# A change to a kernel

A Trainium2 kernel in raw Bass. Each change is traced through the code before it is run; then its result is given, and at the end why.

## The inputs

From the reference program:

~~~python
D_MODEL = 1024
BATCH = 1
SEQ = 256
DEPTH = 2
N_A_LAYERS = DEPTH // 2
N_B_LAYERS = DEPTH - N_A_LAYERS
POOL_WINDOWS = (2, 4, 8, 16)
N_POOL_GROUPS = len(POOL_WINDOWS)
POOL_GROUP = D_MODEL // N_POOL_GROUPS
HEAD_DIM = 64
N_HEADS = D_MODEL // HEAD_DIM
MOBA_BLOCK = 256
MOBA_TOPK = 3
Q_BLOCK = 128
NUM_BUCKETS = 32
MAX_DISTANCE = 128
D_FF = -(-8 * D_MODEL // (3 * 256)) * 256
EPS = 1e-6
DEPTH_2 = 1
F32 = jnp.float32
RMS_EPS = 1e-6
N_ATTN_HEADS = 8
ATTN_HEAD_DIM = 64
ATTN_W = N_ATTN_HEADS * ATTN_HEAD_DIM
IDX_HEADS = 16
IDX_DIM = 32
IDX_Q = IDX_HEADS * IDX_DIM
TOPK_MAX = 256
Q_BLOCK_2 = 64
N_BUCKETS = 32
RWKV_HEADS = 8
RWKV_HEAD = 64
RWKV_W = RWKV_HEADS * RWKV_HEAD
DECAY_LORA = 64
ICLR_LORA = 64
GATE_LORA = 128
RWKV_IN = 3 * RWKV_W + DECAY_LORA + ICLR_LORA + GATE_LORA
GN_EPS = 64e-5
RWKV_START = 3 * ATTN_W + IDX_Q + IDX_DIM + IDX_HEADS
N_IN = RWKV_START + RWKV_IN + 2 * D_MODEL
N_EXPERTS = 64
N_GROUPS = 8
TOPK_GROUPS = 4
MOE_TOPK = 8
def setup_inputs(seed=0):
    out = dict(first_inputs(seed))
    for name, value in second_inputs(seed + 1).items():
        if name != "x":
            out[name + "_2"] = value
    return out
def setup_inputs(seed=0):
    import zlib
    import numpy as np
    out = dict(_drawn_inputs(seed))
    spreads = {}
    factors = {'norm1_g_2': 2.681,
     'k_k_2': 47.576,
     'k_a_2': 4.667,
     'lnx_g_2': 30.829,
     'lnx_b_2': 23.595,
     'final_g_2': 7.565,
     'norm2_g_2': 4.289}
    for name, (base, spread) in spreads.items():
        noise = np.random.default_rng([zlib.crc32(name.encode()), seed]).standard_normal(out[name].shape)
        drawn = base * np.exp(spread * noise) if base else spread * noise
        out[name] = jnp.asarray(drawn.astype(out[name].dtype))
    for name, factor in factors.items():
        out[name] = (out[name] * factor).astype(out[name].dtype)
    return out
~~~

## The kernel

This version passes the check below. Parts that the changes do not touch are left out, as marked.

~~~python
import math
from contextlib import ExitStack
import numpy as np
import concourse.bass as bass
from concourse import mybir
F32 = mybir.dt.float32
BF16 = mybir.dt.bfloat16
F32R = mybir.dt.float32r
I32 = mybir.dt.int32
ALU = mybir.AluOpType
ACT = mybir.ActivationFunctionType
AX_XYZ = mybir.AxisListType.XYZ
AX_X = mybir.AxisListType.X
P = 128
T = 256
TB = T // P
D = 1024
KC = D // P
# ... lines 19 to 116 left out
def build(nc, xT, vec, consts, selector, inv_count, pool_w, ws, rel, lora, router, router_bias, experts, final_row, out):
# ... lines 118 to 120 left out
    with ExitStack() as ctx:
# ... lines 122 to 128 left out
        scr = sb("scr", [P, 14600])
# ... lines 130 to 134 left out
        rt = sb("rt", [P, T])
        rinv = sb("rinv", [P, T])
        small = sb("small", [P, 64])
        mod = sb("mod", [P, 48])
        scale1 = sb("scale1", [P, KC])
# ... lines 140 to 142 left out
        B = [banks[:, i, :] for i in range(8)]
        def view(lo, *dims, base=scr):
            n = int(np.prod(dims))
            v = base[:, lo:lo + n]
            if len(dims) == 2:
                return v.rearrange("p (a b) -> p a b", a=dims[0])
            if len(dims) == 3:
                return v.rearrange("p (a b c) -> p a b c", a=dims[0], b=dims[1])
            return v
# ... lines 152 to 161 left out
        eps, gn_eps, eps_squared = small[:, 0:1], small[:, 1:2], small[:, 36:37]
        h = view(0, KC, T)
        sq = view(2048, KC, T)
        hp, pw_b, pw_c = view(4352, KC, PAD + T), view(6528, KC, PAD + T), view(8704, KC, PAD + T)
        icnt, poolw = view(10880, 4, T), view(11904, 4, 2, T)
        sig_f, gated, act_f = view(4352, 2, T), view(4864, 2, T), view(5376, 2, T)
        h_hi = rounded("h_hi", scr_at + 4 * 5888, KC * T).rearrange("p (c t) -> p c t", c=KC)
        h_lo = rounded("h_lo", scr_at, KC * T).rearrange("p (c t) -> p c t", c=KC)
        up_r = view(2048, T)
# ... lines 171 to 173 left out
        act_lo = [rounded(f"act_lo{q}", scr_at + 4 * (4096 + T * q), T) for q in range(1)] + [rounded("act_lo1", scr_at + 4 * 5632, T)]
        slot_lo = [rounded(f"slot_lo{q}", ring_at + 4 * SLOT * q, SLOT) for q in range(RING)]
        hq = sq
        ex, pts = [view(at, 2, 384) for at in (2048, 2816, 4352)], view(3584, 2, 384)
        nmax, rsum, rrec1, rrec2 = (small[:, lo:lo + 8].rearrange("p (b h s) -> p b h s", b=2, h=2) for lo in (2, 10, 40, 20))
        q1, k1, v1, bias1 = view(4352, KC, T), view(6400, KC, T), view(8448, TB, D), view(10496, HEADS_1, T)
        kv_hi = rounded("kv_hi", scr_at + 4 * 4352, KC * T).rearrange("p (c t) -> p c t", c=KC)
        kv_lo = rounded("kv_lo", scr_at, KC * T).rearrange("p (c t) -> p c t", c=KC)
        hq_hi = slot_lo[PLACE[S_KVQ + 1]][:, 0:KC * T].rearrange("p (c t) -> p c t", c=KC)
        hq_lo = rounded("hq_lo", scr_at + 4 * 2048, KC * T).rearrange("p (c t) -> p c t", c=KC)
        v_hi = [rounded(f"v_hi{q}", scr_at + 4 * at, 2 * TILE) for q, at in enumerate((6400, 10496))]
        v_lo = [rounded(f"v_lo{g}", ring_at + 4 * (SLOT * PLACE[S_KVQ] + 2 * TILE * g), 2 * TILE) for g in range(KC // 2)]
        kq_hi = [slot_lo[PLACE[S_KVQ]][:, q * TILE:(q + 1) * TILE] for q in range(3)]
        o1_hi = rounded("o1_hi", scr_at, KC * T).rearrange("p (c t) -> p c t", c=KC)
        o1_lo = rounded("o1_lo", scr_at + 4 * 10496, KC * T).rearrange("p (c t) -> p c t", c=KC)
        wo_hi = [rounded(f"wo_hi{dc}", scr_at + 4 * at, TILE) for dc, at in enumerate((12544, 2048, 13568, 8448, 12544, 9472, 13568, 8448))]
        csil, csig = small[:, 20:28], small[:, 28:36]
        modrow = view(4352, 3, 512)
        line_sb, sel_sb = view(13952, 2 * T), view(0, 2 * T)
        both_norms, squared = view(9984, KC, P), small[:, 40:48]
        q2, k2, v2, iqT = view(2048, AC, T), view(3072, AC, T), view(4096, TB, ATTN_W), view(5120, AC, T)
        ikr, iw = view(6144, T), view(6400, TB, IDX_HEADS)
        zr = view(6432, ZR, T + 1)
        sig_a, sig_r = view(10032, KC, T), view(12080, KC, T)
        o2, rw = view(0, AC, T), view(1024, AC, T)
        in_hi = slot_lo[4][:, 0:KC * T].rearrange("p (c t) -> p c t", c=KC)
        in_lo = kv_lo
        win_hi = [rounded(f"win_hi{q}", scr_at + 4 * (10032 + TILE * q), TILE) for q in range(4)]
        v2_cols = rounded("v2_hi", scr_at + 4 * 10032, 4 * TILE)
        v2_hi = v2_cols.rearrange("p (t c m) -> p t c m", t=4, c=KC)
        v2_lo_cols = rounded("v2_lo", ring_at + 4 * (SLOT * PLACE[S_WIN + 6] + 2 * TILE), 4 * TILE)
        v2_lo = v2_lo_cols.rearrange("p (t c m) -> p t c m", t=4, c=KC)
        win_late = [slot_lo[4][:, 2 * TILE:], rounded("win_late1", scr_at + 4 * 5120, TILE)]
        win_late += [rounded(f"win_late{q}", ring_at + 4 * (5 * SLOT + 8704 + TILE * (q - 2)), TILE) for q in (2, 3)]
        def spare(lo, *dims):
            return view(5 * SLOT + lo, *dims, base=ring)
        bias2, mask2 = spare(4608, HEADS_2, T), spare(11776, 384)
        relu_i, iwT = view(2048, 8, T), view(4096, T)
        work, top8 = view(14128, 384), view(14512, 2, 8)
# ... lines 213 to 219 left out
        m_ak, m_rb, m_rk, inv = (view(2048 + 1024 * i, NCH * AC, CH) for i in range(4))
        f0 = view(2048, AC, T)
        gn_root, gn_inverse, gn_rows = small[:, 2:18], small[:, 20:36], view(2048, 2 * AC * TB, HEAD)
        inv_t, xm = view(6432, NCH * AC, CH), view(7456, NCH * AC, CH)
        gst, rhs_u, u_sb = view(8480, 2, AC, CH), view(8992, AC, CH), view(9248, AC, CH)
        keep = small[:, 20:34]
        power, power_before, chunk_mask = view(6432, AC, T), view(7456, AC, T), rinv[:]
        p_end = small[:, 40:56].rearrange("p (a b) -> p a b", a=AC)
# ... lines 228 to 239 left out
        score_e, choice, grp8, gsum, gtop, gwork, cwork, sel_e, den = (
            view(6432, TB, EXPERTS), view(6560, TB, EXPERTS), view(6688, TB, GROUPS, 8), view(6816, TB, GROUPS), view(6832, TB, 8),
            view(6848, TB, GROUPS), view(6864, TB, EXPERTS), view(6992, TB, EXPERTS), view(7120, TB))
        mask_e, rank_e, dense_e = view(7122, TB, EXPERTS), view(7250, TB, EXPERTS), view(7378, TB, EXPERTS)
        routerw, rbias = view(12080, KC, EXPERTS), view(12592, EXPERTS)
        beyond, flag = small[:, 58:59], small[:, 59:60].bitcast(I32)
# ... lines 246 to 251 left out
        dense_t = view(4 * SLOT + 2048, T, base=ring)
        gathered_h = [view(7506, KC, OCTET * CAP), view(5 * SLOT, KC, OCTET * CAP, base=ring)]
# ... lines 254 to 258 left out
        slot_gate = [small[:, 56 + q:57 + q] for q in range(2)]
        sig_p, gated_p, act_p, act_pt = view(4352, T), view(4608, T), view(4864, T), view(5120, 2, P)
        out_hi = rounded("out_hi", scr_at + 4 * 5376, D)
        out_lo = rounded("out_lo", scr_at + 4 * 12632, D)
        sig_s, act_s, score_t = [rt[:], view(4352, T)], [rinv[:], view(4608, T)], view(7506, T)
        wb = view(5 * SLOT, UNITS, T, base=ring)
        weighted = view(9728, 2, T)
        x_tok = x[:].rearrange("p c t -> p (c t)").rearrange("p (a d) -> p a d", a=TB)
        z, gate_all, final_all, squares = view(0, TB, D), view(7506, D), view(8530, D), view(9554, TB, D)
        sums, root, inverse = small[:, 40:44].rearrange("p (a b) -> p a b", a=TB), small[:, 44:46], small[:, 46:48]
# ... lines 269 to 271 left out
        sq_ready, ss_ready, rt_ready, h_ready, x_ready = (sem(s) for s in ("sq_ready", "ss_ready", "rt_ready", "h_ready", "x_ready"))
        ones_ready, pe_step, line_copied, line_stored, bias_loaded = (sem(s) for s in ("ones_ready", "pe_step", "line_copied", "line_stored", "bias_loaded"))
        pool_d, pool_y = sem("pool_d"), sem("pool_y")
        gu_ready, gr_ready, sig_ready, act_ready = (sem(s) for s in ("gu_ready", "gr_ready", "sig_ready", "act_ready"))
# ... lines 276 to 297 left out
        br_ready, mixed_ready, both_ready = sem("br_ready"), sem("mixed_ready"), sem("both_ready")
# ... lines 299 to 310 left out
        h_hi_ready, h_lo_ready = sem("h_hi_ready"), sem("h_lo_ready")
# ... lines 312 to 326 left out
            return engine.tensor_tensor(blocks(dst), blocks(src), blocks(tile_masks("levels_t", CH * n)), ALU.mult)
        INV_SET = 4
        def adds_done(n, half, transposed):
            if n == len(LEVELS) - 1:
                return INV_SET + 4 * n + half + 1
            return INV_SET + 4 * n + 2 * half + 1 + transposed
        INV_DONE = adds_done(len(LEVELS) - 1, 1, True)
        M_AK, M_RB = 2 * len(LEVELS) + 1, 2 * len(LEVELS) + 2
        def four_heads(b0):
            return banks[:, b0:b0 + 2, 0:2 * CH].rearrange("p a (b t) -> p a b t", t=CH)
        def by_bank(a):
            return a.rearrange("p (a b) t -> p a b t", a=2)
        def by_parity(a):
            return a.rearrange("p (x i) t -> p i x t", i=2)
        def tile_masks(name, lo=0, n=NCH * AC):
# ... lines 342 to 347 stand in the diff
        KV_PARTS, HQ_PARTS, O1_PARTS, IN_PARTS = KC, 2 * KC, 3 * KC, 5 * KC
        O2_PARTS, RW_PARTS, MIXED_PARTS = 6 * KC, 6 * KC + AC, 7 * KC
        mod_products = B[4][:, 0:48].rearrange("p (j t q) -> p j q t", j=3, t=4)
        mod_rows = slice(0, 3 * 32 + 1)
        PROJ_BANKS = [B[4], B[5], B[7]]
        U_V1, U_K1, U_Q1 = 0, 8, 16
        U_Z = 24
        BR_GROUP = 48
        W_IW, W_IK, W_ZR, W_V, W_Q, W_GATE = 0, 5, 6, 20, 24, 32
        def win_hi_of(i):
            if W_V <= i < W_Q:
                return v2_cols[:, (i - W_V) * TILE:(i - W_V + 1) * TILE]
            return (win_hi if i < W_Q else win_late)[i % 4]
        def win_lo_of(i):
            if W_V <= i < W_Q:
                return v2_lo_cols[:, (i - W_V) * TILE:(i - W_V + 1) * TILE]
            place, cols = win_tile(i)
            return slot_lo[place][:, cols]
        def win_tile(i):
            return PLACE[S_WIN + i // 3], slice(i % 3 * TILE, (i % 3 + 1) * TILE)
        IW_AT, IDX_AT, LO_AT, LORA_AT, DECAY_AT, KK_AT, KK_SQRT_AT, EXP_AT, BONUS_AT = 3, (8, 11, 14, 17), 16, 18, 20, 30, 31, 32, 35
        V_PAIRS = KC // 2
        KQ_TILES = 2 * KC
        WO_ORDER = (0, 2, 1, 3, 5, 4, 6, 7)
        ADA_ORDER = (0, 1, 2, 5, 6, 7, 8, 9, 10, 3, 4, 11, 12, 13, 14, 15)
        def wo_part(dc):
            return V_PAIRS + KQ_TILES + WO_ORDER.index(dc)
        def wo_slot(dc):
            return PLACE[S_O + dc // 3], slice(dc % 3 * TILE, (dc % 3 + 1) * TILE)
        def load_toeplitz(eng, dst, first, heads, signal):
            for a in range(P // SHIFTS):
                start = first * SHIFTS * 2 * T + P - 1 - SHIFTS * a
                src = bass.AP(bias_line.tensor, start, [[2 * T - 1, SHIFTS], [SHIFTS * 2 * T, heads], [1, T]])
                eng.dma_start(dst[SHIFTS * a:SHIFTS * (a + 1)], src).then_inc(signal, 16)
        @block.sync
        def _(sp):
            sp.dma_start(sel_sb[0:BUCKETS + 1, :], selector).then_inc(sel_loaded, 16)
            sp.dma_start(relw[:], rel).then_inc(sel_loaded, 16)
            sp.dma_start(x[:], xT).then_inc(x_loaded, 16)
# ... lines 387 to 407 left out
            for n in range(57, N_SLOTS):
                if n == S_WIN + 10:
# ... lines 410 to 413 left out
                    with nc.allow_non_contiguous_dma(reason="one column a chunk"):
                        sp.dma_start(gate_row.rearrange("a (c p) -> p (a c)", p=P), mod[:, 40:48]).then_inc(rows_loaded, 16)
# ... lines 416 to 457 left out
        def _(pool):
# ... lines 459 to 461 left out
            def second_part(n, dst, src, hi):
                pool.wait_ge(win_w_hi, n + 1)
                nc.gpsimd.tensor_tensor(dst, src, hi.bitcast(F32), ALU.subtract).then_inc(win_w_lo, 1)
# ... lines 465 to 473 left out
            pool.wait_ge(h_hi_ready, (O2_PARTS + AC) // 2)
            nc.gpsimd.tensor_tensor(o2_lo, o2.rearrange("p a t -> p (a t)"), o2_hi.bitcast(F32), ALU.subtract).then_inc(h_lo_ready, AC)
# ... lines 476 to 505 left out
        def _(pe):
            def wait_slot(n):
                pe.wait_ge(landed[PLACE[n]], 16 * LOADS[n])
            def norm_sum(k, bank=B[6], weights=lambda c: ones[:]):
# ... lines 510 to 513 left out
                mm.then_inc(ss_ready, 1)
# ... lines 515 to 531 left out
            def ffn(base, k, done):
                clear_y()
                with pe.Fori(0, 2) as i:
                    for s in range(RING + 1):
                        if s < RING:
                            w, lo, bank = gu_hi[s % 2], slot_lo[PLACE[base + s]], B[4 + s % 2]
                            pe.wait_ge(gu_lo_ready, RING * i + (done + s + 1))
                            for half in range(2):
                                for c in range(KC):
                                    part = slice(half * TILE + c * P, half * TILE + (c + 1) * P)
                                    if s == 0 and half == 0:
                                        pe.wait_ge(h_lo_ready, H_PARTS[k] + c + 1)
# ... lines 544 to 556 left out
            def attention(heads, n0, qT, kT, v, ex, pts, o_banks, o_free, between=None, tail=None):
# ... lines 558 to 586 left out
                for j in range(pairs + 2):
                    if j + 1 < pairs:
                        scores(j + 1)
                    if tail is not None and j >= pairs:
# ... lines 591 to 593 left out
                    if between is not None and j < pairs:
# ... lines 595 to 624 left out
            def proj_three(u, stationary, moving, ready=None, n=T):
# ... lines 626 to 628 left out
                for c in range(KC):
                    if ready is not None:
                        pe.wait_ge(h_lo_ready, ready + c + 1)
# ... lines 632 to 656 left out
            def out_products(dc, c0, c1):
# ... lines 658 to 660 left out
                for c in range(c0, c1):
                    w = slice(c * P, (c + 1) * P)
                    if dc in (0, 2):
                        pe.wait_ge(h_lo_ready, O1_PARTS + c + 1)
# ... lines 665 to 673 left out
            attention(HEADS_1, 0, q1, k1, v1, ex, pts, B[4:5], lambda n: pe.wait_ge(h_lo_ready, O1_PARTS + n), between=two_modulations, tail=out_tail)
# ... lines 675 to 689 left out
            norm_sum(4, B[7], lambda c: both_norms[:, c, :])
# ... lines 691 to 709 left out
            for i in range(48):
                if i == IW_AT:
# ... lines 712 to 715 left out
                if i in IDX_AT:
                    pe.wait_ge(proj_used, U_Z + W_IK + 1)
                    indexer(IDX_AT.index(i))
                if i == LORA_AT:
# ... lines 720 to 724 left out
                if i == KK_AT:
# ... lines 726 to 728 left out
                if i == BONUS_AT:
# ... lines 730 to 732 left out
                if W_V <= i < W_Q:
# ... lines 734 to 736 left out
                    proj_three(u, lambda c: (in_hi[:, c, tokens], in_lo[:, c, tokens]), lambda c: (v2_hi[:, tiles, c, :], v2_lo[:, tiles, c, :]))
# ... lines 738 to 744 left out
                proj_three(u, lambda c: (w_hi[:, c * P:(c + 1) * P], w_lo[:, c * P:(c + 1) * P]), lambda c: (in_hi[:, c, :], in_lo[:, c, :]),
                           IN_PARTS if i == 0 else None)
# ... lines 747 to 880 left out
            pe.wait_ge(h_lo_ready, O2_PARTS + AC)
# ... lines 882 to 897 left out
            pe.wait_ge(h_lo_ready, RW_PARTS + AC)
            for k in range(4, 8):
                branch_products(k, rw_hi, rw_lo)
            for dc in range(KC):
                w_hi, w_lo = branch_tile(8 + dc)
                for c in range(KC):
                    if dc == 0:
                        pe.wait_ge(h_lo_ready, MIXED_PARTS + c + 1)
# ... lines 906 to 917 left out
            for c in range(KC):
                pe.wait_ge(h_ready, H_BASE[6] + c + 1)
# ... lines 920 to 1042 left out
        def _(act):
            def load_table(func):
                nc.scalar.activation(small[:, 60:61], eps, func)
            def norm_squares(k, weight=None, before_last=None):
                if k:
                    load_table(ACT.Sqrt)
                for g in range(4):
                    if before_last is not None and g == 3:
                        before_last()
                    if k == 0:
                        act.wait_ge(x_loaded, 16)
                    else:
                        act.wait_ge(x_ready, X_BASE[k] + g + 1)
                    if weight is not None:
                        nc.scalar.activation(h_hi[:, 2 * g, :], x[:, 2 * g, :], ACT.Copy, scale=vcol(weight, 2 * g))
                        nc.scalar.activation(h_hi[:, 2 * g + 1, :], x[:, 2 * g + 1, :], ACT.Copy, scale=vcol(weight, 2 * g + 1)).then_inc(h_hi_ready, 1)
                    nc.scalar.activation(sq[:, 2 * g:2 * g + 2, :], x[:, 2 * g:2 * g + 2, :], ACT.Square).then_inc(sq_ready, 1)
                act.wait_ge(ss_ready, k + 1)
                bank, floor = (B[7], eps_squared) if k == 4 else (B[6], eps)
                nc.scalar.activation(rt[:], bank[:, 0:T], ACT.Sqrt, scale=1.0 / D, bias=floor).then_inc(rt_ready, 1)
                if k in (1, 3, 6):
                    load_table(ACT.Sigmoid)
            def ffn_start(base):
                act.wait_ge(landed[PLACE[base]], 16 * LOADS[base])
                nc.scalar.activation(gu_hi[0], slot(base)[:, 0:2 * TILE], ACT.Copy).then_inc(gu_hi_ready, 1)
            def ffn(base, done):
                def first_part(dst, s, lo, hi, signal):
                    nc.scalar.activation(dst, slot(base + s)[:, lo:hi], ACT.Copy).then_inc(signal, 1)
# ... lines 1071 to 1082 left out
            def evacuate(u, dst, n=T, func=ACT.Copy):
                act.wait_ge(proj_ready, u + 1)
                nc.scalar.activation(dst, PROJ_BANKS[u % 3][:, 0:n], func).then_inc(proj_used, 1)
            def attention(heads, n0, oT, ex, pts, o_banks, meanwhile=None):
                pairs = heads // 2
                for j in range(pairs + 2):
                    if j < pairs:
                        act.wait_ge(max_ready, n0 + j + 1)
                        for p in range(2):
                            for b, cols in ((0, slice(0, T)), (1, slice(T, T + P))):
                                e = ex[j % len(ex)][:, p, cols]
                                ins = nc.scalar.activation(e, e, ACT.Exp, bias=nmax[:, j % 2, b, p:p + 1], accum_out=rsum[:, j % 2, b, p:p + 1])
                        ins.then_inc(exp_ready, 1)
                    if meanwhile is not None:
                        meanwhile(j)
                    if j >= 2:
                        a = j - 2
                        act.wait_ge(o_ready, n0 + a + 1)
                        nc.scalar.activation(oT[:, a, :], o_banks[a % len(o_banks)][:, 0:T], ACT.Copy).then_inc(o_copied, 1)
                    if 1 <= j <= pairs:
                        act.wait_ge(pt_ready, n0 + j)
                        nc.scalar.activation(pts, banks[:, 2:4, 0:384], ACT.Copy).then_inc(pts_ready, 1)
# ... lines 1105 to 1107 left out
            nc.scalar.activation(line_sb[0:HEADS_1 + HEADS_2, :], B[7][0:HEADS_1 + HEADS_2, :], ACT.Copy).then_inc(line_copied, 1)
            norm_squares(0)
            act.wait_ge(pool_d, 4)
            ffn_start(S_FFN1)
            norm_squares(1, "norm_ffn0")
# ... lines 1113 to 1115 left out
            def first_parts(dst, t0, nt):
# ... lines 1117 to 1120 left out
                nc.scalar.activation(dst, ring[:, lo:lo + nt * TILE], ACT.Copy).then_inc(kvq_w_hi, 1)
            first_parts(v_hi[0], 0, 2)
            norm_squares(2)
            for c in range(0, KC, 2):
                act.wait_ge(h_ready, H_BASE[2] + c + 2)
                nc.scalar.activation(kv_hi[:, c:c + 2, :], h[:, c:c + 2, :], ACT.Copy).then_inc(h_hi_ready, 1)
# ... lines 1127 to 1129 left out
            for g in range(V_PAIRS):
# ... lines 1131 to 1134 left out
                if g == V_PAIRS - 2:
                    keys_queries_parts(0)
                    keys_queries_parts(1)
                    act.wait_ge(h_ready, H_BASE[2] + 2 * KC)
                    for c in range(0, KC, 2):
                        nc.scalar.activation(hq_hi[:, c:c + 2, :], hq[:, c:c + 2, :], ACT.Copy).then_inc(h_hi_ready, 1)
# ... lines 1141 to 1144 left out
            def out_part(dc):
                act.wait_ge(landed[wo_slot(dc)[0]], 16 * LOADS[S_O + dc // 3])
                nc.scalar.activation(wo_hi[dc], slot(S_O + dc // 3)[:, wo_slot(dc)[1]], ACT.Copy).then_inc(kvq_w_hi, 1)
# ... lines 1148 to 1151 left out
                if j == HEADS_1 // 2 + 1:
                    out_part(1)
            attention(HEADS_1, 0, o1_hi, ex, pts, B[4:5], out_parts_meanwhile)
            act.sem_inc(h_hi_ready, KC // 2)
            out_part(3)
            act.wait_ge(w_used, S_O)
            nc.scalar.activation(modrow[mod_rows, :, :], banks[mod_rows, 5:8, :], ACT.Copy).then_inc(mod_copied, 1)
            out_part(5)
            act.wait_ge(res_ready, 1)
            out_part(4)
            act.wait_ge(res_ready, 2)
            out_part(6)
            out_part(7)
            def gate_up_part():
                act.wait_ge(res_ready, 4)
                ffn_start(S_FFN2)
# ... lines 1168 to 1184 stand in the diff
            dsts += [zr[:, c, 1:] for c in ZR_ORDER] + [None] * 4
            dsts += [q2[:, c, :] for c in range(AC)] + [k2[:, c, :] for c in range(AC)]
            dsts += [d[:, c, :] for d in (sig_a, sig_r) for c in range(KC)]
            def indexer(n):
                nk = (n // 2 + 1) * P
                act.wait_ge(idx_ready, n + 1)
                if n:
                    act.wait_ge(relu_used, n)
                for r in range(4):
                    src = B[r].rearrange("p (a t) -> p a t", a=2)[:, :, 0:nk]
                    mm = nc.scalar.activation(relu_i[:, 2 * r:2 * r + 2, 0:nk], src, ACT.Relu)
                mm.then_inc(relu_ready, 1)
            u = U_Z
            for i, d in enumerate(dsts):
                if i + 3 < 48:
                    tile_part(i + 3)
                if i in IDX_AT:
                    indexer(IDX_AT.index(i))
                if i == LO_AT:
# ... lines 1204 to 1206 left out
                if i == DECAY_AT:
                    act.wait_ge(lora_out, 1)
                    for c in range(AC):
                        mm = nc.scalar.activation(b1[:, c, :], B[c // 2][:, c % 2 * T:c % 2 * T + T], ACT.Sigmoid, bias=vcol("decay_w0", c))
                    mm.then_inc(decay_ready, 1)
                    act.wait_ge(lora_out, 2)
                    for c in range(AC):
                        mm = nc.scalar.activation(b5[:, c, :], B[2 + c // 2][:, c % 2 * T:c % 2 * T + T], ACT.Sigmoid, bias=vcol("iclr_a0", c))
                    mm.then_inc(iclr_ready, 1)
                if i == KK_SQRT_AT:
# ... lines 1217 to 1223 left out
                if i == EXP_AT:
                    act.wait_ge(decay_ready, DECAY_SUMS)
                    nc.scalar.activation(power, b1, ACT.Exp, scale=-math.exp(-0.5))
                    nc.scalar.activation(power_before[:, :, 1:], b1[:, :, 0:T - 1], ACT.Exp, scale=-math.exp(-0.5)).then_inc(act_step, 1)
                    act.wait_ge(act_step, 1)
                    nc.scalar.activation(b1, b1, ACT.Exp, scale=math.exp(-0.5)).then_inc(decay_ready, 1)
                if i == W_Q:
                    act.wait_ge(relu_used, 4)
                if W_ZR <= i < W_V:
                    c = ZR_ORDER[i - W_ZR]
                    act.wait_ge(proj_ready, u + 1)
                    nc.scalar.activation(zs[:, c, :], PROJ_BANKS[u % 3][:, 0:T], ACT.Copy, scale=keep[:, c:c + 1])
                    nc.scalar.activation(d, PROJ_BANKS[u % 3][:, 0:T], ACT.Copy, scale=vcol("tshift_mu", c)).then_inc(proj_used, 1)
                else:
                    evacuate(u, d, func=ACT.Copy if i < W_GATE else ACT.Sigmoid)
# ... lines 1239 to 1241 left out
            nc.scalar.activation(b6, banks[:, 6:8, :].rearrange("p a (b t) -> p (a b) t", b=2), ACT.Copy)
# ... lines 1243 to 1245 left out
            for n, dst in enumerate((vt, bt, kt)):
                act.wait_ge(turned, n + 1)
                nc.scalar.activation(dst, pair_bank(2 * n), ACT.Copy).then_inc(turned_used, 1)
            def branch_part(k):
                first_part(BR_HI[k], S_BR + k // 3, k % 3 * TILE, (k % 3 + 1) * TILE)
            nc.scalar.activation(o2_hi, o2.rearrange("p a t -> p (a t)"), ACT.Copy).then_inc(h_hi_ready, AC // 2)
            branch_part(0)
            load_table(ACT.Sqrt)
            for n, (dst, b0) in enumerate(((m_ak, 4), (m_rb, 6))):
                act.wait_ge(pair_ready, n + 4)
                nc.scalar.activation(dst, pair_bank(b0), ACT.Copy).then_inc(turned_used, 1)
            for n in range(len(LEVELS)):
                for half in range(2):
                    act.wait_ge(level_x, 2 * n + half + 1)
                    nc.scalar.activation(level_half(xm, half), x_banks(half), ACT.Copy).then_inc(x_copied, 1)
# ... lines 1261 to 1264 left out
            for c in range(NCH):
                act.wait_ge(rhs_ready, c + 1)
                nc.scalar.activation(by_bank(rhs_u), four_heads(0), ACT.Copy).then_inc(rhs_copied, 1)
# ... lines 1268 to 1270 left out
                nc.scalar.activation(by_bank(u_sb), four_heads(2), ACT.Copy).then_inc(u_copied, 1)
                act.wait_ge(y_ready, c + 1)
                nc.scalar.activation(by_parity(b1[:, :, c * CH:(c + 1) * CH]), four_heads(6), ACT.Copy).then_inc(y_copied, 1)
# ... lines 1274 to 1278 left out
            nc.scalar.activation(gn_root, B[5][:, 0:2 * AC * TB], ACT.Sqrt, scale=1.0 / HEAD, bias=gn_eps).then_inc(roots_ready, 1)
# ... lines 1280 to 1283 left out
            nc.scalar.activation(rw_hi, rw_sum, ACT.Copy).then_inc(h_hi_ready, AC // 2)
# ... lines 1285 to 1287 left out
            for b in range(4):
                act.wait_ge(mixed_ready, b + 1)
                nc.scalar.activation(mixed_hi[:, 2 * b:2 * b + 2, :], branch_bank(b), ACT.Copy).then_inc(h_hi_ready, 1)
# ... lines 1291 to 1295 left out
            norm_squares(6)
            act.wait_ge(logits_ready, 1)
            nc.scalar.activation(score_t[0:EXPERTS, :], B[0][0:EXPERTS, 0:T], ACT.Sigmoid).then_inc(scores_ready, 1)
            act.wait_ge(h_ready, H_BASE[6] + KC)
            for q in (3, 0, 1, 2):
                act.wait_ge(tok_turned, X_TURNS)
                nc.scalar.activation(x_tok[:, q % 2, q // 2 * 512:(q // 2 + 1) * 512], B[(1, 2, 3, 7)[q]], ACT.Copy).then_inc(tok_hi_ready, 1)
            for b in range(4):
                act.wait_ge(tok_turned, X_TURNS + b + 1)
                nc.scalar.activation(tok_hi[:, b // 2, b % 2 * 512:(b % 2 + 1) * 512], B[4 + b], ACT.Copy).then_inc(tok_hi_ready, 1)
# ... lines 1306 to 1309 left out
            nc.scalar.activation(dense_t[0:EXPERTS, :], B[5][0:EXPERTS, 0:T], ACT.Copy).then_inc(gates_copied, 1)
            def copy_gathered(buf, step, bank):
                nc.scalar.activation(gathered_h[buf][:, step, :], bank, ACT.Copy).then_inc(gather_copied, 1)
# ... lines 1313 to 1315 left out
            def octet(i, o, last=False):
                def count(each, more=0):
                    return 2 * each * i + (each * o + more)
                for k in range(4):
# ... lines 1320 to 1322 left out
                    nc.scalar.activation(spread[k % 2].rearrange("p (a t) -> p a t", a=TB), B[6].rearrange("p (a m) -> p a m", a=TB)[:, :, 0:P], ACT.Copy).then_inc(spread_ready, 1)
# ... lines 1324 to 1327 left out
                    nc.scalar.activation(act_pt, B[7][:, 0:2 * P].rearrange("p (f s) -> p f s", f=2), ACT.Copy).then_inc(pair_act_t, 1)
# ... lines 1329 to 1331 left out
                    for half in range(2):
                        act.wait_ge(pair_down, count(8, 2 * k + half + 1))
                        nc.scalar.activation(out_hi[:, half * 512:(half + 1) * 512], B[6 + half], ACT.Copy).then_inc(pair_hi, 1)
# ... lines 1335 to 1353 left out
            for tb in range(TB):
                act.wait_ge(ss_ready, 7 + tb + 1)
                nc.scalar.activation(root[:, tb:tb + 1], inverse[:, tb:tb + 1], ACT.Sqrt, scale=1.0 / D, bias=eps).then_inc(rt_ready, 1)
        @block.vector
        def _(dve):
            steps = [0]
            def then(ins):
                steps[0] += 1
                ins.then_inc(dve_step, 1)
                dve.wait_ge(dve_step, steps[0])
            def norm_scale(k, weight, dst):
                dve.wait_ge(rt_ready, k + 1)
                then(nc.vector.reciprocal(rinv[:], rt[:]))
                for c in range(KC):
                    nc.vector.scalar_tensor_tensor(dst(c), x[:, c, :], weight(c), rinv[:], ALU.mult, ALU.mult).then_inc(h_ready, 1)
            def ffn(base, done, k, weight, start, columns=None, meanwhile=None):
                def second_part(hi, s, lo, to, signal):
                    nc.vector.tensor_tensor(slot_lo[PLACE[base + s]][:, lo:to], slot(base + s)[:, lo:to], hi.bitcast(F32), ALU.subtract).then_inc(signal, 1)
# ... lines 1372 to 1374 left out
                def h_lo_pair(b):
                    dve.wait_ge(h_hi_ready, H_PARTS[k] // 2 + b + 1)
                    for c in (2 * b, 2 * b + 1):
                        nc.vector.scalar_tensor_tensor(h_lo[:, c, :], x[:, c, :], vcol(weight, c), h_hi[:, c, :].bitcast(F32), ALU.mult, ALU.subtract).then_inc(h_lo_ready, 1)
                start(lambda: split_gate_up(0, 0), h_lo_pair)
                dve.wait_ge(rt_ready, k + 1)
                then(nc.vector.reciprocal(rinv[:], rt[:]))
                if columns is not None:
                    columns()
                act_raw = act_f[:, 0, :]
                with dve.Fori(0, 2) as i:
                    for s in range(RING):
# ... lines 1387 to 1399 left out
                        nc.vector.tensor_tensor(act_lo[a], act_raw, act_hi[a].bitcast(F32), ALU.subtract).then_inc(act_ready, 1)
# ... lines 1401 to 1405 left out
                if meanwhile is not None:
                    meanwhile()
                dve.wait_ge(w_used, base + FFN_CHUNKS)
                for b in range(4):
                    xb = x[:, 2 * b:2 * b + 2, :]
                    nc.vector.tensor_tensor(xb, B[b].rearrange("p (a t) -> p a t", a=2), xb, ALU.add).then_inc(x_ready, 1)
            def attention(heads, n0, bias, extra, ex, rrec, o_part=None):
                late, early, buffers = slice(0, T), slice(T, T + P), len(ex)
                for j in range(heads // 2 + 1):
                    if j < heads // 2:
# ... lines 1416 to 1419 left out
                        nc.vector.scalar_tensor_tensor(e[:, :, late], banks[:, 0:2, late], HEAD ** -0.5, bias[:, two_heads, :], ALU.mult, ALU.add)
                        m = nc.vector.scalar_tensor_tensor(e[:, :, early], banks[:, 0:2, early], HEAD ** -0.5, bias[:, two_heads, P:T], ALU.mult, ALU.add)
                        m.then_inc(s_used, 1)
                        dve.wait_ge(s_used, n0 + j + 1)
                        if extra is not None:
                            then(nc.vector.tensor_tensor(e, e, extra.unsqueeze(1).broadcast_to([P, 2, 384]), ALU.add))
                        nc.vector.tensor_reduce(nmax[:, j % 2, 0, :], e[:, :, late], AX_X, ALU.max, negate=True)
                        nc.vector.tensor_reduce(nmax[:, j % 2, 1, :], e[:, :, early], AX_X, ALU.max, negate=True).then_inc(max_ready, 1)
                    if j >= 1:
                        a = (j - 1) % 2
                        dve.wait_ge(exp_ready, n0 + j)
                        then(nc.vector.reciprocal(rrec[:, a], rsum[:, a]))
# ... lines 1432 to 1436 left out
                    if o_part is not None and j >= 3:
                        o_part(j - 3)
            def attention_residual(b):
                dve.wait_ge(res_ready, b + 1)
                xb = x[:, 2 * b:2 * b + 2, :]
                nc.vector.tensor_tensor(xb, B[b].rearrange("p (a t) -> p a t", a=2), xb, ALU.add).then_inc(x_ready, 1)
# ... lines 1443 to 1450 left out
            dve.wait_ge(h_ready, KC)
            W = PAD + T
            then(nc.vector.tensor_tensor(pw_b[:, :, 1:W], hp[:, :, 1:W], hp[:, :, 0:W - 1], ALU.add))
            then(nc.vector.tensor_tensor(pw_c[:, 2:, 3:W], pw_b[:, 2:, 3:W], pw_b[:, 2:, 1:W - 2], ALU.add))
            then(nc.vector.tensor_tensor(pw_b[:, 4:, 7:W], pw_c[:, 4:, 7:W], pw_c[:, 4:, 3:W - 4], ALU.add))
            then(nc.vector.tensor_tensor(pw_c[:, 6:, 15:W], pw_b[:, 6:, 15:W], pw_b[:, 6:, 7:W - 8], ALU.add))
            dve.wait_ge(pool_loaded, 32)
            for g in range(4):
# ... lines 1459 to 1461 left out
                nc.vector.tensor_tensor(hg, hg, hp[:, 2 * g:2 * g + 2, PAD:], ALU.subtract).then_inc(pool_d, 1)
            def pool_residual(g):
                dve.wait_ge(pool_y, g + 1)
                for e in range(2):
                    c = 2 * g + e
                    last = nc.vector.scalar_tensor_tensor(x[:, c, :], B[g][:, e * T:(e + 1) * T], vcol("pool_scale", c), x[:, c, :], ALU.mult, ALU.add)
                last.then_inc(x_ready, 1)
            def second_part(n, dst, hi, at):
                dve.wait_ge(kvq_w_hi, n + 1)
                lo = SLOT * PLACE[S_KVQ] + at
                nc.vector.tensor_tensor(dst, ring[:, lo:lo + dst.shape[-1]], hi.bitcast(F32), ALU.subtract).then_inc(kvq_w_lo, 1)
# ... lines 1473 to 1491 left out
            dve.wait_ge(rt_ready, 3)
            then(nc.vector.reciprocal(rinv[:], rt[:]))
            for c in range(0, KC + 4, 2):
                if c < KC:
                    for n in (c, c + 1):
                        nc.vector.scalar_tensor_tensor(h[:, n, :], x[:, n, :], vcol("kv_norm", n), rinv[:], ALU.mult, ALU.mult).then_inc(h_ready, 1)
                if c >= 4:
                    n = c - 4
                    dve.wait_ge(h_hi_ready, (KV_PARTS + n) // 2 + 1)
                    nc.vector.tensor_tensor(kv_lo[:, n:n + 2, :], h[:, n:n + 2, :], kv_hi[:, n:n + 2, :].bitcast(F32), ALU.subtract).then_inc(h_lo_ready, 2)
            value_parts(1)
            for c in range(KC):
                nc.vector.scalar_tensor_tensor(hq[:, c, :], x[:, c, :], vcol("norm_mixer1", c), rinv[:], ALU.mult, ALU.mult).then_inc(h_ready, 1)
# ... lines 1505 to 1508 left out
            for c in range(0, KC, 2):
                dve.wait_ge(h_hi_ready, (HQ_PARTS + c) // 2 + 1)
                nc.vector.tensor_tensor(hq_lo[:, c:c + 2, :], hq[:, c:c + 2, :], hq_hi[:, c:c + 2, :].bitcast(F32), ALU.subtract).then_inc(h_lo_ready, 2)
# ... lines 1512 to 1514 left out
            def o_part(a):
                dve.wait_ge(o_copied, a + 1)
                nc.vector.tensor_tensor(o1_lo[:, a, :], B[4][:, 0:T], o1_hi[:, a, :].bitcast(F32), ALU.subtract).then_inc(h_lo_ready, 1)
            def out_part(dc):
                dve.wait_ge(kvq_w_hi, wo_part(dc) + 1)
                place, cols = wo_slot(dc)
                nc.vector.tensor_tensor(slot_lo[place][:, cols], slot(S_O + dc // 3)[:, cols], wo_hi[dc].bitcast(F32), ALU.subtract).then_inc(kvq_w_lo, 1)
# ... lines 1522 to 1529 left out
            def second_start(split, h_lo_pair):
# ... lines 1531 to 1539 left out
                dve.wait_ge(mod_turned, 1)
                by_row = lambda a: a.rearrange("p (j q t) -> p j q t", j=3, q=4)
                nc.vector.tensor_tensor(by_row(mod[:]), mod_products, by_row(vecs[:, VEC["ada_b"][0]:VEC["ada_b"][1]]), ALU.add).then_inc(mod_ready, 1)
                split()
                h_lo_pair(3)
            def modulation_columns():
                dve.wait_ge(mod_ready, 1)
                for dst, col, g in ((scale1, 8, "norm1_g"), (scale2, 32, "norm2_g")):
                    last = nc.vector.scalar_tensor_tensor(dst[:], mod[:, col:col + 8], 1.0, vecs[:, VEC[g][0]:VEC[g][1]], ALU.add, ALU.mult)
                then(last)
            def both_norms_weights():
                final = vecs[:, VEC["final_norm"][0]:VEC["final_norm"][1]]
                nc.vector.tensor_scalar(keep, vecs[:, VEC["tshift_mu"][0]:VEC["tshift_mu"][1]], -1.0, 1.0, ALU.mult, ALU.add)
                then(nc.vector.tensor_tensor(squared, final, final, ALU.mult))
                then(nc.vector.tensor_scalar(squared, squared, EPS, None, ALU.add))
                then(nc.vector.tensor_tensor(scale1[:], scale1[:], final, ALU.mult))
# ... lines 1556 to 1562 stand in the diff
                    if c < KC:
                        nc.vector.scalar_tensor_tensor(h[:, c, :], x[:, c, :], scale[:, c:c + 1], rinv[:], ALU.mult, ALU.mult).then_inc(dve_step, 1)
# ... lines 1565 to 1578 stand in the diff
            causal = cst("causal")
            parts = {1: slice(0, T), 0: slice(T, T + P)}
            then(nc.vector.memset(zr[:, :, 0:1], 0.0))
            dve.wait_ge(rt_ready, 6)
            then(nc.vector.reciprocal(rinv[:], rt[:]))
            for c in range(KC):
                last = nc.vector.scalar_tensor_tensor(x[:, c, :], x[:, c, :], vcol("final_norm", c), rinv[:], ALU.mult, ALU.mult)
            then(last)
            then(nc.vector.memset(chunk_mask, 1.0))
            then(nc.vector.memset(chunk_mask.rearrange("p (c t) -> p c t", t=CH)[:, :, 0:1], 0.0))
            def token_shift(lo, hi):
                dve.wait_ge(proj_used, U_Z + W_ZR + (ZR_ORDER.index(hi - 1) + 1))
                nc.vector.tensor_tensor(zs[:, lo:hi, :], zs[:, lo:hi, :], zr[:, lo:hi, 0:T], ALU.add).then_inc(shifted, hi - lo)
            for n in range(4):
                qb, cp = n // 2, n % 2
                nk = (qb + 1) * P
                dve.wait_ge(relu_ready, n + 1)
                for r in range(4):
                    for cc in range(2):
                        head = (2 * cp + cc) * 4 + r
                        acc, rl, w = work[:, parts[qb]], relu_i[:, 2 * r + cc, 0:nk], iw[:, qb, head:head + 1]
                        prev = causal[:, parts[qb]] if cp == 0 and r == 0 and cc == 0 else acc
                        then(nc.vector.scalar_tensor_tensor(acc, rl, w, prev, ALU.mult, ALU.add))
# ... lines 1602 to 1604 left out
            def top_keys(rounds):
                for it in range(rounds):
                    for qb in range(2):
                        last = nc.vector.max(top8[:, qb, :], work[:, parts[qb]])
                    then(last)
                    for qb in range(2):
                        last = nc.vector.match_replace(work[:, parts[qb]], top8[:, qb, :], work[:, parts[qb]], TAKEN)
# ... lines 1612 to 1615 left out
            then(nc.vector.tensor_tensor(mask2, mask2, causal, ALU.add))
# ... lines 1617 to 1625 left out
            per_chunk(lambda c: nc.vector.tensor_scalar(b3[:, c, :], b5[:, c, :], 1.0, vcol("k_a", c), ALU.subtract, ALU.mult))
            then(nc.vector.scalar_tensor_tensor(k_t, b3, 1.0, k_t, ALU.add, ALU.mult))
# ... lines 1628 to 1630 left out
            per_chunk(lambda c: nc.vector.tensor_tensor_scan(b1[:, c, :], chunk_mask, b1[:, c, :], 0.0, ALU.mult, ALU.add))
# ... lines 1632 to 1637 left out
            then(nc.vector.reciprocal(b6, b6))
# ... lines 1639 to 1657 left out
            per_chunk(lambda c: nc.vector.scalar_tensor_tensor(b2[:, c, :], b2[:, c, :], vcol("lnx_b", c), b6[:, c, :], ALU.add, ALU.mult))
# ... lines 1659 to 1673 left out
            def level_add(a, half, src, count):
                dve.wait_ge(level_d, count - INV_SET)
                nc.vector.tensor_tensor(level_half(a, half), level_half(a, half), src(half), ALU.add).then_inc(inv_ready, 1)
# ... lines 1677 to 1682 left out
            for c in range(NCH - 1):
# ... lines 1684 to 1687 left out
                if c:
                    dve.wait_ge(y_ready, c)
                    then(nc.vector.tensor_tensor(g_new, four_heads(4), g_old, ALU.add))
# ... lines 1691 to 1696 left out
            nc.vector.scalar_tensor_tensor(b1, full, -1.0 / HEAD, b1, ALU.mult, ALU.add).then_inc(head_terms_ready, 1)
# ... lines 1698 to 1700 left out
            then(nc.vector.reciprocal(gn_inverse, gn_root))
# ... lines 1702 to 1704 left out
            nc.vector.tensor_tensor(full, full, b2, ALU.add).then_inc(rw_ready, 1)
            dve.wait_ge(h_hi_ready, (RW_PARTS + AC) // 2)
            nc.vector.tensor_tensor(rw_lo, rw_sum, rw_hi.bitcast(F32), ALU.subtract).then_inc(h_lo_ready, AC)
            two = lambda a, b: a[:, 2 * b:2 * b + 2, :]
            def mixed_part(b):
                dve.wait_ge(h_hi_ready, MIXED_PARTS // 2 + b + 1)
                nc.vector.tensor_tensor(two(mixed_lo, b), branch_bank(b), two(mixed_hi, b).bitcast(F32), ALU.subtract).then_inc(h_lo_ready, 2)
# ... lines 1712 to 1715 left out
            for b in range(4):
                dve.wait_ge(br_ready, b + 5)
                then(nc.vector.tensor_tensor(two(sig_r, b), branch_bank(4 + b), two(sig_r, b), ALU.mult))
                nc.vector.tensor_tensor(branch_bank(b), branch_bank(b), two(sig_r, b), ALU.add).then_inc(mixed_ready, 1)
# ... lines 1720 to 1722 left out
            def gated_residual(first, sem_of, gate):
                for b in range(4):
                    dve.wait_ge(sem_of, first + 2 * b + 2) if first is not None else None
                    for c in (2 * b, 2 * b + 1):
                        last = nc.vector.scalar_tensor_tensor(x[:, c, :], B[b][:, c % 2 * T:c % 2 * T + T], mod[:, gate + c:gate + c + 1], x[:, c, :], ALU.mult, ALU.add)
                    last.then_inc(x_ready, 1)
            gated_residual(4, res_ready, 16)
            norm_modulated(6, scale2, 24)
# ... lines 1731 to 1734 left out
            then(nc.vector.tensor_tensor(choice, score_e, rbias.unsqueeze(1).broadcast_to([P, TB, EXPERTS]), ALU.add))
# ... lines 1736 to 1740 left out
            then(nc.vector.tensor_tensor(gsum, grp8[:, :, :, 0], grp8[:, :, :, 1], ALU.add))
# ... lines 1742 to 1750 left out
            then(nc.vector.tensor_tensor(by_group(choice), by_group(choice), gwork.unsqueeze(3).broadcast_to([P, TB, GROUPS, 8]), ALU.add))
# ... lines 1752 to 1760 left out
            then(nc.vector.tensor_reduce(den, sel_e, AX_X, ALU.add))
            then(nc.vector.reciprocal(den, den))
# ... lines 1763 to 1765 left out
            for b in range(4):
                dve.wait_ge(tok_hi_ready, X_TURNS + b + 1)
                part = (slice(None), b // 2, slice(b % 2 * 512, (b % 2 + 1) * 512))
                nc.vector.tensor_tensor(tok_lo[part], B[4 + b], tok_hi[part].bitcast(F32), ALU.subtract).then_inc(tok_lo_ready, 1)
            then(nc.vector.tensor_copy(gate_hi, sel_e))
            nc.vector.tensor_tensor(gate_lo, sel_e, gate_hi.bitcast(F32), ALU.subtract)
            dve.wait_ge(rank_ready, 1)
            nc.vector.scalar_tensor_tensor(rank_e, mask_e, -NOT_CHOSEN, B[6][:, 0:2 * EXPERTS].rearrange("p (a e) -> p a e", a=TB), ALU.mult, ALU.add).then_inc(gates_ready, 1)
# ... lines 1774 to 1782 left out
            nc.vector.tensor_reduce(beyond, mask_e.rearrange("p a e -> p (a e)"), AX_X, ALU.add).then_inc(beyond_ready, 1)
# ... lines 1784 to 1792 left out
            def octet(i, o, last=False):
                def count(each, more=0):
                    return 2 * each * i + (each * o + more)
                for k in range(4):
# ... lines 1797 to 1803 left out
                    for j in range(2):
                        of_slot = B[6][CAP * j:CAP * (j + 1), :].rearrange("p (a b h e) -> p a b h e", a=TB, b=2, h=2)[:, :, 1, :, bass.ds(count(8, 2 * k + j), 1)]
                        ins = nc.vector.tensor_reduce(slot_gate[b][CAP * j:CAP * (j + 1), :], of_slot, AX_XYZ, ALU.add)
# ... lines 1807 to 1809 left out
                    for half in range(2):
                        dve.wait_ge(pair_hi, count(8, 2 * k + half + 1))
                        part = (slice(None), slice(half * 512, (half + 1) * 512))
                        ins = nc.vector.tensor_tensor(out_lo[part], B[6 + half], out_hi[part].bitcast(F32), ALU.subtract)
# ... lines 1814 to 1840 left out
            for b in range(4):
                then(nc.vector.tensor_tensor(z[halves[b]], B[b], row_half(gate_all, b), ALU.mult))
                nc.vector.tensor_tensor(z[halves[b]], z[halves[b]], x_tok[halves[b]], ALU.add).then_inc(x_ready, 1)
            for tb in range(TB):
                dve.wait_ge(sq_ready, SQ_BASE[7] + 2 * tb + 2)
                nc.vector.tensor_tensor(inverse[:, tb:tb + 1], sums[:, tb, 0:1], sums[:, tb, 1:2], ALU.add).then_inc(ss_ready, 1)
            for tb in range(TB):
                dve.wait_ge(rt_ready, 7 + tb + 1)
                then(nc.vector.reciprocal(inverse[:, tb:tb + 1], root[:, tb:tb + 1]))
# ... lines 1850 to 1922 left out
~~~

## The check

Each version is built for the chip and then run in the instruction-level simulator with its race detector on. The run must end, and the outputs must be finite and agree with the reference within bounds. A version can fail by a data race, a semaphore race, a deadlock, NaN or inf, wrong values, a read of memory that it has not written, or a refusal by the build. The simulator fills memory that was never written with NaN and refuses most reads of bytes that still belong to an earlier tile.

## Change 1, to the kernel above

~~~diff
--- before.py
+++ after.py
@@ -342,6 +342,9 @@
             a = CONST[name][0] + lo
             return con[:, a:a + CH].unsqueeze(1).broadcast_to([P, n, CH])
         H_BASE = {2: 8, 5: 24, 6: 32}
+        in_factor = B[6][:, T:2 * T]
+        def scaled_x(c):
+            return B[c // 2][:, c % 2 * T:c % 2 * T + T]
         SQ_BASE = {0: 0, 1: 4, 2: 8, 3: 12, 4: 16, 6: 20, 7: 24}
         X_BASE = {1: 0, 2: 4, 3: 8, 4: 12, 6: 16, 7: 20}
         H_PARTS = {1: 0, 3: 4 * KC}
@@ -1168,17 +1171,20 @@
             norm_squares(3, "norm_ffn1", before_last=gate_up_part)
             act.wait_ge(mod_turned, 1)
             ffn(S_FFN2, FFN_CHUNKS)
-            norm_squares(4)
             def first_part(dst, n, lo, hi):
                 act.wait_ge(landed[PLACE[n]], 16 * LOADS[n])
                 nc.scalar.activation(dst, slot(n)[:, lo:hi], ACT.Copy).then_inc(win_w_hi, 1)
             def tile_part(i):
                 first_part(win_hi_of(i), S_WIN + i // 3, i % 3 * TILE, (i % 3 + 1) * TILE)
-            for i in range(3):
-                tile_part(i)
+            tile_part(0)
+            norm_squares(4)
+            tile_part(1)
             for c in range(0, KC, 2):
                 act.wait_ge(h_ready, H_BASE[5] + c + 2)
-                nc.scalar.activation(in_hi[:, c:c + 2, :], h[:, c:c + 2, :], ACT.Copy).then_inc(h_hi_ready, 1)
+                for n in (c, c + 1):
+                    mm = nc.scalar.activation(in_hi[:, n, :], scaled_x(n), ACT.Identity, bias=mod[:, n:n + 1])
+                mm.then_inc(h_hi_ready, 1)
+            tile_part(2)
             act.wait_ge(ss_ready, 6)
             nc.scalar.activation(rt[:], B[6][:, 0:T], ACT.Sqrt, scale=1.0 / D, bias=eps).then_inc(rt_ready, 1)
             dsts = [iwT] + [iqT[:, c, :] for c in range(AC)] + [ikr]
@@ -1556,7 +1562,18 @@
                 dve.wait_ge(gu_ready, 2 * FFN_CHUNKS)
                 nc.vector.tensor_copy(both_norms, squared.unsqueeze(2).broadcast_to([P, KC, P])).then_inc(both_ready, 1)
             ffn(S_FFN2, FFN_CHUNKS, 3, "norm_ffn1", second_start, modulation_columns, meanwhile=both_norms_weights)
-            def norm_modulated(k, scale, shift, parts=None):
+            dve.wait_ge(rt_ready, 5)
+            dve.wait_ge(ss_ready, 6)
+            then(nc.vector.reciprocal(in_factor, rt[:]))
+            for c in range(0, KC + 2, 2):
+                if c < KC:
+                    for n in (c, c + 1):
+                        nc.vector.scalar_tensor_tensor(scaled_x(n), x[:, n, :], scale1[:, n:n + 1], in_factor, ALU.mult, ALU.mult).then_inc(h_ready, 1)
+                if c >= 2:
+                    dve.wait_ge(h_hi_ready, (IN_PARTS + c) // 2)
+                    for n in (c - 2, c - 1):
+                        nc.vector.scalar_tensor_tensor(in_lo[:, n, :], scaled_x(n), mod[:, n:n + 1], in_hi[:, n, :].bitcast(F32), ALU.add, ALU.subtract).then_inc(h_lo_ready, 1)
+            def norm_modulated(k, scale, shift):
                 dve.wait_ge(rt_ready, k + 1)
                 then(nc.vector.reciprocal(rinv[:], rt[:]))
                 for c in range(KC + 1):
@@ -1565,14 +1582,7 @@
                     if c:
                         dve.wait_ge(dve_step, steps[0] + c)
                         nc.vector.tensor_scalar(h[:, c - 1, :], h[:, c - 1, :], mod[:, shift + c - 1:shift + c], None, ALU.add).then_inc(h_ready, 1)
-                    if parts is not None and c >= 4 and c % 2 == 0:
-                        parts(c - 4)
                 steps[0] += KC
-            def input_parts(c):
-                dve.wait_ge(h_hi_ready, (IN_PARTS + c) // 2 + 1)
-                nc.vector.tensor_tensor(in_lo[:, c:c + 2, :], h[:, c:c + 2, :], in_hi[:, c:c + 2, :].bitcast(F32), ALU.subtract).then_inc(h_lo_ready, 2)
-            norm_modulated(4, scale1, 0, parts=input_parts)
-            input_parts(KC - 2)
             dve.wait_ge(iw_turned, 1)
             nc.vector.tensor_scalar(iw, B[0][:, 0:TB * IDX_HEADS].rearrange("p (a h) -> p a h", a=TB), IDX_HEADS ** -0.5 * IDX_DIM ** -0.5, None, ALU.mult).then_inc(iw_ready, 1)
             dve.wait_ge(iw_ready, 1)
~~~

### Trace

1. The diff, hunk by hunk.
- Hunk 1 adds `in_factor`, which is bank 6 columns 256:512, and `scaled_x(c)`, a half of banks 0 to 3.
- Hunk 2 is on ScalarE. `tile_part(0)` moves ahead of `norm_squares(4)`, `tile_part(1)` follows it, and `tile_part(2)` comes after the input parts. `in_hi` is now made from PSUM with `ACT.Identity` and a bias `mod[:, n:n+1]`.
- Hunk 3 is on VectorE. `reciprocal` writes `in_factor`, a loop writes `scaled_x` and `in_lo`, and `wait_ge(ss_ready, 6)` is new.
- Hunk 4 removes `parts`, `input_parts` and the `norm_modulated(4, ...)` call. The waits that go are `rt_ready` 5 (restated), the per-chunk `dve_step` waits and the `h_hi_ready` waits (restated).

2. Counts of the new loops. `H_BASE[5]` is 24. VectorE raises `h_ready` once per chunk, so ScalarE's waits are 26, 28, 30 and 32, met after chunks 1, 3, 5 and 7. `IN_PARTS` is 40, so VectorE waits for `h_hi_ready` at (40+2)/2 = 21 when c = 2, then 22, 23, and 24 when c = 8. ScalarE increments once per pair from 20, giving 21 to 24. `h_lo_ready` rises once per chunk, eight in all, and the PE waits `IN_PARTS + c + 1` = 41 to 48. The totals agree with the old ones, and no cycle forms here: pair c+2 is produced before VectorE waits on pair c.

3. Do ScalarE and VectorE meet in a bank of `scaled_x`? Chunks c and c+1 share bank c//2. At c = 0 VectorE writes bank 0. At c = 2 it writes bank 1 while ScalarE reads bank 0, then waits 21, after which it reads bank 0. At c = 6 it writes bank 3 while ScalarE is on bank 2 or earlier. At c = 8 it waits 24 before reading bank 3. The banks in use differ each time.

4. Do earlier or later PE users of banks 0 to 3 collide? The FFN's `dve.wait_ge(w_used, base + FFN_CHUNKS)` precedes the residual reads, which precede these writes on VectorE. Later, projection i = 0 waits through `h_lo_ready` 48, and the uses at `IW_AT` = 3 and `IDX_AT` = 8 come after it on the PE. That covers VectorE's last read of bank 3.

5. Bank 6. The second sum lands in `B[6][:, 0:T]`, and `dve.wait_ge(ss_ready, 6)` puts `in_factor` after it. ScalarE's later Sqrt reads the same bank, but it follows the wait for `h_ready` 32, by which time VectorE has finished with `in_factor`. It also protects `rt`, which VectorE reads in the reciprocal before that overwrite. The PE lines that issue the second sum are left out, so whether it could wait on something later is not judged.

6. Operands. `scaled_x` takes `x` from SBUF and `in_factor` from PSUM; `in_lo` takes `scaled_x` from PSUM and `in_hi` from SBUF. The Trainium skill's PSUM page allows a VectorE instruction one tensor input from PSUM, and writes there are 4-byte fp32. The reciprocal writes PSUM from SBUF. The Identity activation with a `[P, 1]` bias is an ordinary form. `in_lo` occupies scratch 0:2048, free of `h` now and formerly of `h_lo`, whose PE readers precede `w_used`.

7. The moved `tile_part(0)`. Which bytes does it write? `win_hi_of(0)` is `win_hi[0]`, at `scr_at + 4 * (10032 + TILE * 0)`. A tile is KC × P = 1024 columns, as the slices `w_hi[:, c * P:(c + 1) * P]` for eight chunks show. So ScalarE writes scratch columns 10032:11056.

8. Who holds those columns then? `both_norms` is `view(9984, KC, P)`, columns 9984:11008. The overlap is 10032:11008, 976 of its 1024 columns. VectorE writes `both_norms` in `both_norms_weights`, after `gu_ready` reaches `2 * FFN_CHUNKS`, and signals `both_ready`. The PE reads it in `norm_sum(4, B[7], lambda c: both_norms[:, c, :])`.

9. Is the ScalarE write ordered after that PE read? In the old order, `norm_squares(4)` ended with `act.wait_ge(ss_ready, 5)`, so the sum had consumed `both_norms` before `tile_part(0)`. In the new order, `first_part` waits only for `landed[PLACE[n]]`, a weight load. The new call comes before ScalarE even issues the `Square` instructions whose `sq_ready` feeds the sum. So the PE cannot have finished the sum, and the protecting wait now follows the write.

10. Is it at least ordered with VectorE's write? The printed ScalarE code waits on nothing that `both_norms_weights` signals. `both_ready` goes to the sum, and `landed` is a DMA count. The DMA's own waits are left out, but no printed line links it to `both_ready`. So VectorE's `tensor_copy` and ScalarE's Copy can land in either order on 976 columns: a write against a write with no order between them.

11. Consequence in each order. If ScalarE is last, the sum for norm 4 uses weights of the input projection instead of `final_norm² + eps`, giving a wrong or even negative argument to Sqrt. If VectorE is last, the PE's `w_hi` for i = 0 is ruined. GpSimd's `second_part`, released by `win_w_hi` 1, also reads `win_hi[0]` against that VectorE write.

12. The other two tile parts. `tile_part(1)` writes 11056:12080, beyond 11008, and runs after `ss_ready` 5. `tile_part(2)` writes 12080:13104 after the input parts; `proj_three` still has its hi count raised in order 1, 2, 3. Neither touches `both_norms`.

13. Weighing. The PSUM rewrite holds on the printed lines. The early `tile_part(0)` does not: it overwrites `both_norms` before its reader, and is unordered with its writer. The overlap is certain, so a race between ScalarE and VectorE at 10032:11008 is the expected first report. On a chip, wrong values or a NaN from the Sqrt would be the result if hidden DMA waits happened to order the two writes.

Verdict before the run: it fails with a data race (chance of passing: 4 in 100).

### Result

The version failed with a data race.

~~~text
RaceCondition: Single-core race (core 0)
WRITE(scr) without proper synchronization with prior op READ(win_hi0_89) which is Pool instruction #10, but this WRITE is only synchronized with Pool instructions through #4.
Prior Instruction I-549 :  PL TensorTensor wait:S[win_weights_hi]>=1 out=[dt.float32r@slot_lo5_64_set:[[3072, 128], [1, 1024]]] in=[dt.float32@ring_set+15360:[[33792, 128], [1, 1024]], dt.float32@win_hi0_89_set:[[1024, 128], [1, 1024]]] op=AluOpType.subtract  update:S[win_weights_lo]++1
Current Instruction I-10260 : DVE TensorCopy wait:S[gu_ready]>=44 out=[dt.float32@scr_set+9984:[[14600, 128], [1, 1024]]] in=[dt.float32@small_set+40:[[64, 128], [1, 8], [0, 128]]]  update:S[both_ready]++1
~~~

## Trying a fix

Steps 7 to 10 found this fault. The late access is VectorE's `tensor_copy` at `scr_set+9984`, after `gu_ready` 44; the earlier one is Pool's read of `win_hi0_89`, released by `win_weights_hi` 1. Step 11 names that pair; the Pool ordering stops at #4, short of #10.

~~~diff
--- before.py
+++ after.py
@@ -1177,6 +1177,6 @@
             def tile_part(i):
                 first_part(win_hi_of(i), S_WIN + i // 3, i % 3 * TILE, (i % 3 + 1) * TILE)
+            norm_squares(4)
             tile_part(0)
-            norm_squares(4)
             tile_part(1)
             for c in range(0, KC, 2):
~~~

ScalarE again passes `ss_ready` 5 before it writes `win_hi[0]`, so the copy into `both_norms` and its PE readers are finished, and Pool's read follows through `win_w_hi`. The parts keep order 0, 1, 2 and every count stays. The PSUM rewrite remains, with the second sum's left-out waits and the new bank 6 use as the risk of a hidden second fault. The printed handshakes hold, so a pass is likely. Chance of passing: 87 in 100.

The patched version passed the check.

The run confirms that the order in the patch is enough in the simulator; the patched version was not run on a chip. It cures the fault: the write to `win_hi[0]` again follows the sum that reads `both_norms`. The PSUM rewrite and the later `tile_part(2)` stay. It gives up the early start of `tile_part(0)`. Another place to mend would be the address of `both_norms`, if there are columns that nothing still uses.

## Why change 1 failed

The deciding rule is from the code: where two views share columns and engines use them, at least one of them writing, the uses need a semaphore path between them. The Trainium skill's architecture page adds that engines run in parallel and are ordered only by semaphores. In the passing kernel, `act.wait_ge(ss_ready, k + 1)` inside `norm_squares(4)` was that path. Without it a chip would be harmed (not run): in the reported order weight columns are overwritten before the PE's first projection reads them, and in the other the norm's weights are lost.

The trace in hindsight. Steps 7 to 9 decided it, and step 11 named the reported pair, "reads `win_hi[0]` against that VectorE write". Step 13 is false in "a race between ScalarE and VectorE at 10032:11008 is the expected first report": the message pairs the GpSimd TensorTensor read, I-549, with the VectorE TensorCopy. Its "it overwrites `both_norms` before its reader" fits only the order in which ScalarE writes last; in the reported order VectorE's copy comes after and overwrites `win_hi[0]`. The other counts recompute: 26 to 32, 21 to 24, 41 to 48. Step 5 left the second sum's PE lines open and step 10 the DMA's waits. The result shows that no hidden DMA wait orders the VectorE write after the GpSimd read. The patched version keeps the PSUM rewrite and passes, which settles the doubt of step 5 in the simulator only.

To carry over. When a copy moves ahead of a call that holds a semaphore wait, compare its destination's columns with every other view of that scratch, and list the later engines its increment releases, because their accesses can race too.
